# A change to a kernel

A Trainium2 kernel in raw Bass. Each change is traced through the code before it is run; then its result is given, and at the end why.

## The inputs

From the reference program:

~~~python
D_MODEL = 2048
BATCH = 1
SEQ = 512
DEPTH = 2
DEC_BATCH = 8
DEC_SEQ = 8
PAST_LEN = 1024
PAGE_SIZE = 128
N_A_LAYERS = DEPTH // 2
N_B_LAYERS = DEPTH - N_A_LAYERS
D_CONV = D_MODEL
CONV_WIDTH = 3
N_HEADS = 16
Q_LORA_RANK = 512
KV_LORA_RANK = 512
QK_NOPE_DIM = 128
QK_ROPE_DIM = 64
V_HEAD_DIM = 128
D_ATTN = N_HEADS * V_HEAD_DIM
SOFTMAX_SCALE = (QK_NOPE_DIM + QK_ROPE_DIM) ** -0.5
ROPE_THETA = 10000.0
RMS_EPS = 1e-6
Q_BLOCK = 128
kernel_name = "yoco_shortconv_mla_step"
_drawn_inputs = setup_inputs
def setup_inputs(seed: int = 0) -> dict:
    key = jax.random.key(seed)
    ks = jax.random.split(key, 26)
    f32 = jnp.float32
    n_pages = PAST_LEN // PAGE_SIZE
    n_used = DEC_BATCH * n_pages
    n_pool = n_used + max(1, n_used // 4)
    nrm = lambda k, shape, s: jax.random.normal(k, shape, f32) * s
    page_table = jax.random.permutation(ks[0], n_pool)[:n_used].reshape(DEC_BATCH, n_pages).astype(jnp.int32)
    return {
        'x_prompt': nrm(ks[1], (BATCH, SEQ, D_MODEL), 1.0),
        'x_sample': nrm(ks[2], (DEC_BATCH, DEC_SEQ, D_MODEL), 1.0),
        'state_conv': nrm(ks[3], (N_A_LAYERS, DEC_BATCH, CONV_WIDTH - 1, D_CONV), 1.0),
        'cache_ckv': nrm(ks[4], (n_pool, PAGE_SIZE, KV_LORA_RANK), 1.0),
        'cache_kpe': nrm(ks[5], (n_pool, PAGE_SIZE, QK_ROPE_DIM), 1.0),
        'page_table': page_table,
        'c_prompt': nrm(ks[6], (BATCH, D_MODEL), 1.0),
        'c_sample': nrm(ks[7], (DEC_BATCH, D_MODEL), 1.0),
        'w_ada': nrm(ks[8], (DEPTH, D_MODEL, 3 * D_MODEL), 0.5 * D_MODEL ** -0.5),
        'b_ada': nrm(ks[9], (DEPTH, 3 * D_MODEL), 0.02),
        'g_pre': 1.0 + nrm(ks[10], (DEPTH, D_MODEL), 0.02),
        'g_post': 1.0 + nrm(ks[11], (DEPTH, D_MODEL), 0.02),
        'conv_w_in': nrm(ks[12], (N_A_LAYERS, D_MODEL, 4 * D_CONV), D_MODEL ** -0.5),
        'conv_w': nrm(ks[13], (N_A_LAYERS, CONV_WIDTH, D_CONV), CONV_WIDTH ** -0.5),
        'conv_w_out': nrm(ks[14], (N_A_LAYERS, D_CONV, D_MODEL), D_CONV ** -0.5),
        'kv_g_in': 1.0 + nrm(ks[15], (D_MODEL,), 0.02),
        'kv_w_down': nrm(ks[16], (D_MODEL, KV_LORA_RANK + QK_ROPE_DIM), D_MODEL ** -0.5),
        'kv_g_latent': 1.0 + nrm(ks[17], (KV_LORA_RANK,), 0.02),
        'kv_w_up': nrm(ks[18], (KV_LORA_RANK, N_HEADS, QK_NOPE_DIM + V_HEAD_DIM), KV_LORA_RANK ** -0.5),
        'mla_w_in': nrm(ks[19], (N_B_LAYERS, D_MODEL, Q_LORA_RANK + D_ATTN), D_MODEL ** -0.5),
        'mla_g_q': 1.0 + nrm(ks[20], (N_B_LAYERS, Q_LORA_RANK), 0.02),
        'mla_w_uq': nrm(ks[21], (N_B_LAYERS, Q_LORA_RANK, N_HEADS * (QK_NOPE_DIM + QK_ROPE_DIM)), Q_LORA_RANK ** -0.5),
        'mla_w_out': nrm(ks[22], (N_B_LAYERS, D_ATTN, D_MODEL), D_ATTN ** -0.5),
    }
def setup_inputs(seed=0):
    import zlib
    import numpy as np
    out = dict(_drawn_inputs(seed))
    spreads = {}
    factors = {'g_post': 7.071, 'kv_g_in': 2.749, 'kv_g_latent': 2.977, 'mla_g_q': 8.0}
    for name, (base, spread) in spreads.items():
        noise = np.random.default_rng([zlib.crc32(name.encode()), seed]).standard_normal(out[name].shape)
        drawn = base * np.exp(spread * noise) if base else spread * noise
        out[name] = __import__('jax').numpy.asarray(drawn.astype(out[name].dtype))
    for name, factor in factors.items():
        out[name] = (out[name] * factor).astype(out[name].dtype)
    return out
~~~

## The kernel

This version passes the check below. Parts that the changes do not touch are left out, as marked.

~~~python
from contextlib import ExitStack
import numpy as np
import concourse.bass as bass
from concourse import mybir
F32 = mybir.dt.float32
F32R = mybir.dt.float32r
I32 = mybir.dt.int32
ALU = mybir.AluOpType
ACT = mybir.ActivationFunctionType
AX = mybir.AxisListType
P = 128
D = 2048
KT = D // P
TP = 512
NB, NS = 8, 8
TS = NB * NS
T = TP + TS
HALF = T // 2
H = 16
R = 512
CT = R // P
NOPE, ROPE, VD = 128, 64, 128
RH = ROPE // 2
# ... lines 24 to 26 left out
BEGUN = 1
SCALE = (NOPE + ROPE) ** -0.5
# ... lines 29 to 31 left out
QT = TP // P
SO_BEGUN = G
CH = 1024
CH3 = 2 * 3 * P
CH2 = 2 * 2 * P
HK = KT // 2
PROD = 7
UNITS = 2 * KT - 1
RING = 6
FIRST8 = 40
NM = NB + 1
# ... lines 43 to 49 stand in the diff
PAIRS = KT // 2
W_PAIR = W_PLAIN + 4
W_KV = W_PAIR + PROD * (PAIRS - 1)
S_KV = W_PRE + 4 * (UNITS + PAIRS)
RAW_TURNS = W_PRE // 2 + UNITS + 2 + PAIRS - 1
PART_TURNS = 16 * (W_PRE // 2)
A21_TURNS = 16 * (FIRST8 // 8)
W_MLA = W_KV + W_THREE + 2 + 1
W_GATE = W_MLA + 2 * CT
GATES_BEFORE = 3
W_MIX = W_GATE + 4 * GATES_BEFORE
W_REST = W_MIX + 5 * (H // G)
W_GRP = W_MLA + 2 * (CT + H) + H // G
W_OUT = W_GRP + 6 * (H // G)
W_PAIR2 = W_OUT + 4
S_PAIRS = (W_PRE + 4 * UNITS, W_OUT + S_KV - W_KV)
RAW_BEFORE = [[W_PRE // 2 + UNITS + 2] * 2,
              [RAW_TURNS + len([c for c in range(W_KV, W_PAIR2) if c % 2 == s]) for s in range(2)]]
# ... lines 68 to 71 left out
for _name, _w in (("bada", 96), ("gpre", 2 * KT), ("gpost", 2 * KT), ("gin", KT), ("glat", CT), ("gq", CT),
                  ("cw", 3 * KT), ("c", KT * 32), ("state", KT * NB * 2), ("ident", P), ("ones", P),
# ... lines 74 to 78 left out
class Chunk:
    def __init__(self, c, k=0, i=None):
        self.c, self.k, self.i = c, k, i
    def __add__(self, d):
        return Chunk(self.c + d, self.k, self.i)
    def at(self, d=0):
        return self.c + d if self.i is None else self.i * self.k + (self.c + d)
    @property
    def slot(self):
        return self.c % 2
    def turns(self):
        first = self.c // 2 + 1 if self.c < W_PRE else (self.c - W_KV) // 2 + (RAW_TURNS + 1)
        return first if self.i is None else self.i * (self.k // 2) + first
    def src(self):
        return self.at() if self.c < W_PRE else self.at(S_KV - W_KV)
def build(nc, wstream, adastream, x_in, small_in, cos_in, sin_in, pages, ptab, wk_in, wv_in,
          y_out, cst_out, ckv_out, kpe_out, rope_park, y_park):
    with ExitStack() as ctx:
# ... lines 97 to 100 left out
        def at(name, off, shape, dt=F32):
            n = int(np.prod(shape[1:]))
            assert off + n <= arena_floats, (name, off + n)
            return nc.alloc_sbuf_tensor_at(name, shape, dt, offset=base + 4 * off)
# ... lines 105 to 109 left out
        def sem(name):
            return ctx.enter_context(nc.semaphore(name))
        xo = place(KT * T)
        X = at("x_residual", xo, [P, KT * T])
        TL = at("t_lo", xo, [P, KT, 2, HALF], F32R)
        QA = at("q_latent", xo, [P, CT * T])
# ... lines 116 to 125 left out
        B1 = at("tiles", bo, [P, KT * T])
# ... lines 127 to 131 left out
        WH = at("w_hi", place(2 * CH), [P, 2, CH], F32R)
        WL = at("w_lo", place(2 * CH), [P, 2, CH], F32R)
        po = place(2 * KT * T)
        OH = at("operand_hi", po, [P, KT * T], F32R)
        OL = at("operand_lo", po + KT * T, [P, KT * T], F32R)
# ... lines 137 to 162 left out
        MOD = at("mod", mo, [P, 96, NM])
# ... lines 164 to 166 left out
        AT = at("mod_scale", place(KT * NM), [P, KT, NM])
# ... lines 168 to 173 left out
        R0 = at("rstd0", ro, [P, T])
# ... lines 175 to 207 left out
        PS = ctx.enter_context(nc.psum_tensor("ps", [P, 8, 512], F32))
# ... lines 209 to 212 left out
        def pair(p, rows=P):
            return PS[0:rows, 2 * p:2 * p + 2, 0:HALF]
        def tile_pairs(ap):
            return ap.rearrange("p (k a n) -> p k a n", a=2, n=T)
        def halves(ap):
            return ap.rearrange("p (a n) -> p a n", a=2)
# ... lines 219 to 235 left out
        def pair_raw(y, q, slot):
            return 16 * (RAW_BEFORE[y][slot] + q)
# ... lines 238 to 243 left out
        def toks(ap):
            return ap.rearrange("p (b t) -> p b t", b=NB)
        raw_landed = [sem(f"raw_landed{i}") for i in range(2)]
        w_hi_ready, w_lo_ready, w_used = sem("w_hi_ready"), sem("w_lo_ready"), sem("w_used")
# ... lines 248 to 255 left out
        ada_used, ada_turned, mod_done = sem("ada_used"), sem("ada_turned"), sem("mod_done")
        silu_c, stat_done = sem("silu_c"), sem("stat_done")
        var_ready, root_ready = sem("var_ready"), sem("root_ready")
        cols_made, col_roots, col_rstd = sem("cols_made"), sem("col_roots"), sem("col_rstd")
        rstd_out = sem("rstd_out")
        xsq_ready, xsq_used = [sem(f"xsq_ready{i}") for i in range(2)], [sem(f"xsq_used{i}") for i in range(2)]
        h_raw, h_hi, h_ready = sem("h_raw"), sem("h_hi"), sem("h_ready")
        u_done, z_ready, gate_done = sem("u_done"), sem("z_ready"), sem("gate_done")
        y_hi, y_ready, gain_ready = sem("y_hi"), sem("y_ready"), sem("gain_ready")
        co = {k: [sem(f"co_{k}{i}") for i in range(2)] for k in ("sq", "sq_used", "evac", "scaled")}
        x1_ready, x1sq, x1sq_used = sem("x1_ready"), [sem(f"x1sq{i}") for i in range(2)], [sem(f"x1sq_used{i}") for i in range(2)]
        xg_hi, xg_ready, x_parked = sem("xg_hi"), sem("xg_ready"), sem("x_parked")
# ... lines 268 to 273 stand in the diff
        qn_raw, latents_hi, latents_ready = sem("qn_raw"), sem("latents_hi"), sem("latents_ready")
        rope_evac = sem("rope_evac")
        rope_turned, rope_hi, rope_lo = sem("rope_turned"), sem("rope_hi"), sem("rope_lo")
        rope_parked = [sem(f"rope_parked{i}") for i in range(2)]
        qpe_landed = sem("qpe_landed")
        ckvs_ready, ckv_stored = sem("ckvs_ready"), sem("ckv_stored")
        q_hi, q_lo, k_hi, k_lo = sem("q_hi"), sem("q_lo"), sem("k_hi"), sem("k_lo")
        wk_landed = [sem(f"wk_landed{i}") for i in range(G)]
        v_evac = sem("v_evac")
        qlat_done, qlat_evac = sem("qlat_done"), sem("qlat_evac")
        score_done, bias_ready, exp_done, p_ready = sem("score_done"), sem("bias_ready"), sem("exp_done"), sem("p_ready")
# ... lines 285 to 299 left out
        def _(sp):
            def load_w(n, width=CH):
                if n.i is not None or n.c >= 2:
                    sp.wait_ge(w_lo_ready, n.at(-1))
                src = wstream[bass.ds(n.src(), 1), :, 0:width].rearrange("a p n -> p (a n)")
                sp.dma_start(WR[:, n.slot, 0:width], src).then_inc(raw_landed[n.slot], 16)
            def load_ada(blk, j, dst, landed):
                src = adastream[bass.ds(blk, 1), bass.ds(j, 1), :, :].rearrange("a b p n -> p (a b n)")
                sp.dma_start(dst, src).then_inc(landed, 16)
            sp.dma_start(SM[:, :], small_in).then_inc(small_landed, 16)
            for q in range(4):
                w = KT * T // 4
                sp.dma_start(X[:, q * w:(q + 1) * w], x_in[:, q * w:(q + 1) * w]).then_inc(x_landed[q], 16)
            sp.dma_start(PTB[:, :], ptab).then_inc(tables_landed, 16)
            def load_part(unit, part, dst, landed):
                sp.dma_start(dst, wstream[bass.ds(unit * 4 + (W_PRE + part), 1), :, :].rearrange("a p n -> p (a n)")).then_inc(landed, 16)
            load_w(Chunk(0), CH2)
            load_w(Chunk(1), CH2)
            for i in range(ADA0):
                for j in range(8):
                    c = 8 * i + j
                    slot = ring_slot[c]
                    if ring_turn[c] > 1:
                        sp.wait_ge(ada_used, max(d for d in range(c) if ring_slot[d] == slot) + 1)
# ... lines 324 to 332 left out
            for part, dst, landed in ((0, RA11, raw_landed[0]), (1, RA12, raw_landed[1])):
                sp.wait_ge(w_lo_ready, W_PRE - 1 + part)
# ... lines 335 to 345 left out
            def park_y(m):
                sp.wait_ge(gate_done, m + 1)
                for a in range(2):
                    sp.dma_start(y_park[:, bass.ds(m * T + a * HALF, HALF)], Y[a][:, :]).then_inc(y_parked, 16)
            def unit_loads(m, u):
# ... lines 351 to 357 left out
                sp.wait_ge(w_lo_ready, operand(m, u, 4).at(1))
                load_part(unit + 1, 2, RA21[:, :], a21_landed)
                sp.wait_ge(w_lo_ready, operand(m, u, 5).at(1))
# ... lines 361 to 363 left out
                sp.wait_ge(w_lo_ready, operand(m, u, 6).at(1))
# ... lines 365 to 375 left out
            for q, idx in enumerate((1, 2, 4)):
# ... lines 377 to 384 left out
                sp.dma_start(B1[:, 4 * q * T:4 * (q + 1) * T], y_park[:, 4 * q * T:4 * (q + 1) * T]).then_inc(x_landed[q], 16)
            sp.wait_ge(w_lo_ready, operand(m, 0, 5).at(1))
# ... lines 387 to 389 left out
            sp.wait_ge(w_lo_ready, operand(m, 0, 6).at(1))
            load_part(UNITS + 1, 3, RA22[:, :], a22_landed)
            sp.wait_ge(w_used, operand(m, 0, 6).at(1))
            sp.dma_start(B1[:, 12 * T:15 * T], y_park[:, 12 * T:15 * T]).then_inc(x_landed[3], 16)
            for i, (unit, part) in enumerate(((UNITS, 1), (UNITS, 3), (UNITS + 1, 0), (UNITS + 1, 1))):
                sp.wait_ge(w_lo_ready, W_PLAIN + i + 1)
# ... lines 396 to 410 left out
            def x_back(g):
                c = slice(4 * g * T, 4 * (g + 1) * T)
                sp.dma_start(X[:, c], x_in[:, c]).then_inc(x_landed[g], 16)
            def b1_back(first, end):
                c = slice(first * T, end * T)
                sp.dma_start(B1[:, c], y_park[:, c]).then_inc(x_landed[first // 4], 16)
            def pair_loads(y, q):
                n = pair_unit(y, q)[0]
                if q < PAIRS - 1:
# ... lines 420 to 423 left out
                    sp.wait_ge(w_lo_ready, pair_operand(y, q, 4).at(1))
                    load_pair(y, q + 1, 2, RA21[:, :], a21_landed)
                    sp.wait_ge(w_lo_ready, pair_operand(y, q, 5).at(1))
                    load_pair(y, q + 1, 1, RA12, raw_landed[1])
                    park_pair(y, q - 1)
                    sp.wait_ge(w_lo_ready, pair_operand(y, q, 6).at(1))
# ... lines 430 to 450 left out
            for n in range(W_KV + 2, W_MLA + 2):
                load_w(Chunk(n))
                if n == W_MLA:
                    sp.wait_ge(x1_ready, KT)
                    sp.dma_start(y_out, X[:, :]).then_inc(x_parked, 16)
# ... lines 456 to 473 left out
            sp.dma_start(kpe_out, KPE[0:ROPE, :]).then_inc(stored, 16)
# ... lines 475 to 562 left out
        def _(pool):
            def rest(n, width=CH):
                pool.wait_ge(w_hi_ready, n.at(1))
                pool.tensor_tensor(WL[:, n.slot, 0:width], WR[:, n.slot, 0:width], WH[:, n.slot, 0:width].bitcast(F32),
                                   ALU.subtract).then_inc(w_lo_ready, 1)
# ... lines 568 to 582 left out
        def _(pe):
            def tile(n, p, ready=None, each=None, hi=OH, lo=OL, kts=KT, cols=P, split=2):
                per = kts // split
                last = None
                for q in range(split):
                    c = n + q
                    pe.wait_ge(w_hi_ready, c.at(1))
                    for kk in range(per):
                        k = q * per + kk
                        if each:
                            each(k)
                        if ready:
                            pe.wait_ge(ready, k + 1)
                        for a in range(2):
                            for x in (hi, lo):
                                pe.matmul(PS[0:cols, 2 * p + a, 0:HALF], WH[:, c.slot, kk * cols:(kk + 1) * cols],
                                          x[:, k * T + a * HALF:k * T + (a + 1) * HALF],
                                          start=(k == 0 and x is hi), stop=False)
                    pe.wait_ge(w_lo_ready, c.at(1))
                    for kk in range(per):
                        k = q * per + kk
                        for a in range(2):
                            last = pe.matmul(PS[0:cols, 2 * p + a, 0:HALF], WL[:, c.slot, kk * cols:(kk + 1) * cols],
                                             hi[:, k * T + a * HALF:k * T + (a + 1) * HALF],
                                             start=False, stop=(k == kts - 1))
                    last.then_inc(w_used, 1)
# ... lines 609 to 625 left out
            def ada_chunk(j, slot, turns, bank, third=False):
                pe.wait_ge(ada_landed[slot], turns * 16)
# ... lines 628 to 635 left out
            def two_tiles(n, i):
                for w in (WH, WL):
                    pe.wait_ge(w_hi_ready if w is WH else w_lo_ready, n.at(1))
# ... lines 639 to 651 left out
            def product(c, hi, lo, bank, first, last):
                pe.wait_ge(w_hi_ready, c.at(1))
# ... lines 654 to 657 left out
                pe.wait_ge(w_lo_ready, c.at(1))
# ... lines 659 to 668 left out
            def unit(m, u, mods):
                n = 2 * m + u
                a, b, c = (0, 1, 2) if u else (3, 4, 5)
                def modulation(slot):
                    for j in mods[slot]:
                        if j == 0:
                            pe.wait_ge(ada_turned, m + ADA0)
                        slot = j % 3
# ... lines 677 to 711 left out
            def column_sums(added, n):
                for s in added:
                    pe.wait_ge(s, n + BEGUN)
                for a in range(2):
                    last = pe.matmul(PS[:, 6 + a, 0:HALF], small("ones"), ACC[:, a * HALF:(a + 1) * HALF],
                                     start=True, stop=True)
                last.then_inc(stat_done, 1)
            def column_rstd(added, n, use):
                for s in added:
                    pe.wait_ge(s, n + BEGUN)
# ... lines 722 to 729 left out
            def add_squares(ready, used, k, n):
                pe.wait_ge(ready[k % 2], k // 2 + 1)
# ... lines 732 to 735 left out
            pe.sem_inc(pv_done, BEGUN)
# ... lines 737 to 757 left out
            def plain_part(c, banks, blocks, first, split, ready):
                pe.wait_ge(w_hi_ready, c.at(1))
                for (hi, lo), bank, halves_ready in zip(blocks, banks, ready):
                    for k in range(HK):
                        if k % (HK // 2) == 0:
                            pe.wait_ge(split, halves_ready[k // (HK // 2)])
# ... lines 764 to 766 left out
                pe.wait_ge(w_lo_ready, c.at(1))
# ... lines 768 to 775 left out
            def plain_pair(first, split):
# ... lines 777 to 779 left out
                plain_part(first + 2, (0, 1), (B21, B22), False, split, late)
                plain_part(first + 3, (2, 7), (B21, B22), False, split, late)
# ... lines 782 to 785 left out
            def pair_products(y, q):
# ... lines 787 to 791 left out
                elif q == 2:
                    for j in range(2):
                        pe.wait_ge((co, wo)[y]["evac"][j], 1 + BEGUN)
                else:
                    pe.wait_ge((co, wo)[y]["evac"][0], q - 1 + BEGUN)
# ... lines 797 to 814 left out
                if q == 1:
                    pe.wait_ge(t_lo, 10 + 4 * y)
                product(pair_operand(y, q, 6), *U_4, b, False, True)
            for q in range(1, PAIRS):
                pair_products(0, q)
            column_rstd(co["sq_used"], PAIRS, 1)
            pe.wait_ge(part_evac, evacuated(UNITS - 2 + PAIRS, "c21"))
            for j in range(2):
                pe.wait_ge(co["evac"][j], KT // 2 + BEGUN)
            for i in range(W_THREE):
                three_tiles(Chunk(W_KV + i), i, xg_ready, each=lambda k: add_squares(x1sq, x1sq_used, k, KT))
# ... lines 826 to 837 stand in the diff
                    tile(n + 2 * j, j)
            for j in range(2):
                pe.wait_ge(qa_evac[j], CT // 2 + BEGUN)
            gate_tiles(0, Chunk(W_MLA + 2 * CT))
            column_sums(qa_sq_used, CT // 2)
            for i in range(1, GATES_BEFORE):
                gate_tiles(i, Chunk(W_GATE + 4 * i))
            def rope_tiles(g, n):
                if g:
                    pe.wait_ge(rope_evac, g)
                pe.wait_ge(w_hi_ready, n.at(1))
                for w in (WH, WL):
                    if w is WL:
                        pe.wait_ge(w_lo_ready, n.at(1))
                    for k in range(CT):
                        for p in range(2):
                            for a in range(2):
                                for x in (QNH, QNL) if w is WH else (QNH,):
                                    last = pe.matmul(PS[:, 4 + 2 * p + a, 0:HALF],
                                                     w[:, n.slot, k * 256 + p * P:k * 256 + (p + 1) * P],
                                                     x[:, k * T + a * HALF:k * T + (a + 1) * HALF],
                                                     start=(w is WH and k == 0 and x is QNH),
                                                     stop=(w is WL and k == CT - 1))
# ... lines 861 to 867 left out
            for j in range(2):
                pe.wait_ge(z1_evac[j], H // 2 + BEGUN)
            pe.wait_ge(rope_evac, H // G)
            with pe.Fori(0, H // G) as g:
                n = Chunk(W_GRP, 6, g)
                def key_tiles(nn, c):
                    pe.wait_ge(w_hi_ready, nn.at(1))
                    for w in (WH, WL):
                        if w is WL:
                            pe.wait_ge(w_lo_ready, nn.at(1))
                        for jj in range(2):
                            for k in range(CT):
                                for x in (CKH, CKL) if w is WH else (CKH,):
                                    last = pe.matmul(PS[:, 2 * c + jj, :], w[:, nn.slot, k * 256 + jj * P:k * 256 + (jj + 1) * P],
                                                     x[:, k * TP:(k + 1) * TP], start=(w is WH and k == 0 and x is CKH),
                                                     stop=(w is WL and k == CT - 1))
                    last.then_inc(w_used, 1)
                def value_tiles(nn, c):
                    pe.wait_ge(w_hi_ready, nn.at(1))
                    for w in (WH, WL):
                        if w is WL:
                            pe.wait_ge(w_lo_ready, nn.at(1))
# ... lines 890 to 898 left out
                def query_tiles(nn, c):
                    pe.wait_ge(w_hi_ready, nn.at(1))
                    for w in (WH, WL):
                        if w is WL:
                            pe.wait_ge(w_lo_ready, nn.at(1))
# ... lines 904 to 950 left out
                def values(j):
                    pe.wait_ge(o_done, g * G + (j + BEGUN))
# ... lines 953 to 961 left out
                pe.wait_ge(qlat_evac, g * G + BEGUN)
                query_tiles(n, 0)
                pe.wait_ge(o_done, g * G + BEGUN)
# ... lines 965 to 988 left out
            def sample_scores(b, first):
# ... lines 990 to 999 left out
                if not first:
                    pe.wait_ge(olt_evac, b + (BEGUN - 1))
# ... lines 1002 to 1004 left out
            def sample_turn(b):
# ... lines 1006 to 1011 left out
                pe.transpose(PS[0:NS, 6, 0:P], PRS[:, PAST:PAST + NS], ident).then_inc(str_done, 1)
# ... lines 1013 to 1029 left out
            pe.wait_ge(qlat_evac, H + BEGUN)
            pe.wait_ge(o_done, H + BEGUN)
# ... lines 1032 to 1057 left out
        def _(act):
            def round_w(n, width=CH):
                if n.i is not None or n.c >= 2:
                    act.wait_ge(w_used, n.at(-1))
                act.wait_ge(raw_landed[n.slot], n.turns() * 16)
                act.activation(WH[:, n.slot, 0:width], WR[:, n.slot, 0:width], ACT.Copy).then_inc(w_hi_ready, 1)
# ... lines 1064 to 1066 left out
            def root(k, reg):
                act.wait_ge(var_ready, k)
                r = RS[(reg - 1) % 2]
                act.activation(r[:, :], r[:, :], ACT.Sqrt).then_inc(root_ready, 1)
            for s in (*co["evac"], *wo["evac"], *qa_evac, *z1_evac):
                act.sem_inc(s, BEGUN)
            act.wait_ge(small_landed, 16)
            act.activation(small("c"), small("c"), ACT.Silu).then_inc(silu_c, 1)
            for k in range(KT):
# ... lines 1076 to 1079 left out
                act.activation(TT[k % 2][:, :], X[:, k * T:(k + 1) * T], ACT.Square).then_inc(xsq_ready[k % 2], 1)
            root(1, 1)
            def split_high(kh, a, h, done):
                lo = h * (HK // 2)
                dst = part_block(OH, kh, a, lo, HK // 2) if (kh, a) != (0, 1) else BH[:, lo:lo + HK // 2, :]
                act.activation(dst, part_block(B1, kh, a, lo, HK // 2), ACT.Copy).then_inc(done, 1)
# ... lines 1086 to 1092 left out
            def round_plain(i):
# ... lines 1094 to 1096 left out
                act.activation(WH[:, c.slot, :], WR[:, i % 2, :], ACT.Copy).then_inc(w_hi_ready, 1)
            def blocks(kh, a, lo=0, n=HK):
                return X[:, :].rearrange("p (k a n) -> p k a n", a=2, n=HALF)[:, HK * kh + lo:HK * kh + lo + n, a, :]
            def mixed_hi(kind, kh, a, raw, lo=0, n=HK):
                act.wait_ge(t_raw, raw)
                act.activation(TH[:, kind, lo:lo + n, :], blocks(kh, a, lo, n), ACT.Copy).then_inc(t_hi, 1)
            def round_part(c, raw, ready, count):
                act.wait_ge(ready, count)
                act.wait_ge(w_used, c.at(-1))
                act.activation(WH[:, c.slot, :], raw, ACT.Copy).then_inc(w_hi_ready, 1)
            for i in range(W_PRE):
                round_w(Chunk(i), CH2)
                for k in (2 * i, 2 * i + 1):
                    act.wait_ge(h_raw, k + 1)
                    act.activation(OH[:, k * T:(k + 1) * T], X[:, k * T:(k + 1) * T], ACT.Copy).then_inc(h_hi, 1)
# ... lines 1112 to 1117 left out
            def unit(m, u, first=False, last=False):
# ... lines 1119 to 1132 left out
                act.activation(P1[v][:, :], PS[:, a, 0:HALF], ACT.Copy).then_inc(part_copied, 1)
# ... lines 1134 to 1139 left out
                act.activation(P5[v][:, :], PS[:, c, 0:HALF], ACT.Copy).then_inc(part_copied, 1)
# ... lines 1141 to 1173 left out
            def mixed_out(kind, kh, a, raw):
                act.wait_ge(t_raw, raw)
                act.activation(TH2[:, kind, :, :], part_block(B1, kh, a), ACT.Copy).then_inc(t_hi, 1)
# ... lines 1177 to 1186 left out
            def pair_square(y, q, j, a):
# ... lines 1188 to 1195 left out
                act.wait_ge((co, wo)[y]["sq_used"][j], q + BEGUN)
# ... lines 1197 to 1217 left out
            def pair_rounds(y, q):
# ... lines 1219 to 1227 left out
                act.activation(P1[v][:, :], PS[:, a, 0:HALF], ACT.Copy).then_inc(part_copied, 1)
# ... lines 1229 to 1233 left out
                act.activation(P5[v][:, :], PS[:, c, 0:HALF], ACT.Copy).then_inc(part_copied, 1)
# ... lines 1235 to 1240 left out
            def pair_stage(y):
# ... lines 1242 to 1246 left out
                if y == 0:
                    round_w(Chunk(W_KV))
# ... lines 1249 to 1252 left out
                if y == 0:
                    round_w(Chunk(W_KV + 1))
            pair_stage(0)
            column_root(1)
            act.wait_ge(cols_made, 2)
            act.activation(halves(R1[:, :]), PS[:, 6:8, 0:HALF], ACT.Copy).then_inc(rstd_out, 1)
            for k in range(KT):
                act.wait_ge(x1_ready, k + 1)
                if k >= 2:
                    act.wait_ge(x1sq_used[k % 2], k // 2)
                act.activation(TT[k % 2][:, :], X[:, k * T:(k + 1) * T], ACT.Square).then_inc(x1sq[k % 2], 1)
                act.activation(OH[:, k * T:(k + 1) * T], X[:, k * T:(k + 1) * T], ACT.Copy, scale=small("gin", k, 1)).then_inc(xg_hi, 1)
# ... lines 1265 to 1304 stand in the diff
                    if between and j == 0:
                        between()
                    round_w(n + (2 * j + 1))
                    dst = B1[:, i * (2 * T) + j * T:i * (2 * T) + (j + 1) * T]
                    act.activation(halves(dst), pair(j), ACT.Silu).then_inc(z1_evac[j], 1)
            gate_tiles(0, Chunk(W_MLA + 2 * CT + 2))
            root(4, 5)
            for k in range(CT):
                act.wait_ge(qn_raw, k + 1)
                act.activation(QNH[:, k * T:(k + 1) * T], QA[:, k * T:(k + 1) * T], ACT.Copy).then_inc(latents_hi, 1)
            def rope_high(g):
                act.wait_ge(rope_turned, g + 1)
                for t in (0, 2):
                    act.activation(RSP[t + 1][:, :], ROT[t][:, 0:TP], ACT.Copy, scale=SCALE).then_inc(rope_hi, 1)
            for i in range(1, GATES_BEFORE):
                gate_tiles(i, Chunk(W_GATE + 4 * i + 2))
            for g in range(H // G):
                gate_tiles(GATES_BEFORE + g, Chunk(W_MIX + 5 * g + 2), (lambda: rope_high(g - 1)) if g else None)
                round_w(rope_chunk(g) + 2)
# ... lines 1324 to 1328 left out
            for k in range(CT):
                act.activation(CKH[:, k * TP:(k + 1) * TP], CKV[:, k * T:k * T + TP], ACT.Copy).then_inc(latents_hi, 1)
            act.wait_ge(latents_ready, CT)
            act.wait_ge(kpe_ready, 1)
            for r in range(2):
                act.activation(KHH[r * ROPE:(r + 1) * ROPE, :], KPE[0:ROPE, 0:TP], ACT.Copy).then_inc(latents_hi, 1)
            with act.Fori(0, H // G) as g:
                n = Chunk(W_GRP + 2, 6, g)
                act.wait_ge(ckv_stored, 16)
                for c in range(2):
                    round_w(n + c)
                    for jj in range(2):
                        h = 2 * c + jj
                        act.activation(halves(QNHI[:, h, :]), pair(h), ACT.Copy, scale=SCALE)
                        act.activation(QNS[:, h, :], PS[:, 2 * h + 1, HALF - P:HALF], ACT.Copy).then_inc(q_hi, 1)
                for c in range(2):
                    round_w(n + (2 + c))
                    for jj in range(2):
                        j = 2 * c + jj
                        act.activation(KTH[:, j * TP:(j + 1) * TP], PS[:, j, :], ACT.Copy).then_inc(k_hi, 1)
# ... lines 1349 to 1356 left out
                def evac(j):
                    for c in range(3):
                        w = 4 * P if c < 2 else 2 * P
                        act.wait_ge(tr_done, g * 12 + (3 * j + c + 1))
                        act.activation(PT[:, 4 * c * P:4 * c * P + w], PS[:, 4 + c, 0:w], ACT.Copy).then_inc(pt_evac, 1)
# ... lines 1362 to 1366 left out
                for t in range(QT):
                    act.activation(V[:, t, :], PS[:, 4 + t, :], ACT.Copy).then_inc(v_evac, 1)
# ... lines 1369 to 1382 left out
            def sample_probs(b):
                act.wait_ge(str_done, b * 3 + 2)
                act.activation(PTS[:, 4 * P:8 * P], PS[:, 5, :], ACT.Copy).then_inc(spt_a, 1)
            def sample_out(b):
                act.wait_ge(s_norm, b + 1)
                act.wait_ge(spv_done, b + 1)
                act.activation(OLS[:, :], PS[:, 7, :], ACT.Copy, scale=MX[:, 12:13]).then_inc(ols_ready, 1)
# ... lines 1390 to 1409 left out
        def _(dve):
            steps = [0, None]
            def step(ins):
                ins.then_inc(dve_step, 1)
                steps[0] += 1
                if steps[1] is None:
                    dve.wait_ge(dve_step, steps[0])
                else:
                    i, per, first = steps[1]
                    dve.wait_ge(dve_step, (i - first) * per + steps[0] if first else i * per + steps[0])
# ... lines 1420 to 1429 left out
            def rstd(k, n, reg):
                r = RS[(reg - 1) % 2]
                dve.wait_ge(stat_done, k)
                dve.tensor_scalar(halves(r[:, :]), PS[:, 6:8, 0:HALF], 1.0 / n, EPS, ALU.mult, ALU.add).then_inc(var_ready, 1)
# ... lines 1434 to 1442 left out
            def mod_bias(n, dst, bias):
                dve.wait_ge(ada_turned, n)
                dve.tensor_tensor(dst, TURN[:, :, 0:NM].rearrange("p (a k) n -> p a k n", a=2) if len(dst.shape) == 4 else TURN[:, :, 0:NM],
                                  bias, ALU.add).then_inc(mod_done, 1)
# ... lines 1447 to 1450 left out
            def modulate(tile, k, shift, raw, prompt=True):
                if prompt:
                    t = tile[:, 0:TP]
                    dve.tensor_scalar(t, t, AT[:, k, 0:1], MOD[:, shift + k, 0:1], ALU.mult, ALU.add)
                s = toks(tile[:, TP:T])
                step(dve.tensor_tensor(s, s, AT[:, k, 1:NM].unsqueeze(2).broadcast_to([P, NB, NS]), ALU.mult))
                dve.tensor_tensor(s, s, MOD[:, shift + k, 1:NM].unsqueeze(2).broadcast_to([P, NB, NS]), ALU.add).then_inc(raw, 1)
            def rest(k, hi_done, n, ready):
                dve.wait_ge(hi_done, n)
                c = slice(k * T, (k + 1) * T)
                dve.tensor_tensor(OL[:, c], B1[:, c], OH[:, c].bitcast(F32), ALU.subtract).then_inc(ready, 1)
            for s in (*co["sq_used"], *wo["sq_used"], *qa_sq_used, kv_sq_used, qlat_evac, o_done, olt_evac):
                dve.sem_inc(s, BEGUN)
# ... lines 1464 to 1467 left out
            def mix(out, x, y, lo, n):
                dve.tensor_tensor(blocks(X, *out, lo, n), blocks(X, *x, lo, n), blocks(X, *y, lo, n), ALU.subtract).then_inc(t_raw, 1)
# ... lines 1470 to 1486 left out
            def part_lo(c, raw):
                dve.wait_ge(w_hi_ready, c.at(1))
                dve.tensor_tensor(WL[:, c.slot, :], raw, WH[:, c.slot, :].bitcast(F32), ALU.subtract).then_inc(w_lo_ready, 1)
# ... lines 1490 to 1579 left out
            def unit(m, u, consume, last=False, first=False):
# ... lines 1581 to 1598 left out
                dve.tensor_tensor(C12[v][:, :], PS[:, b, 0:HALF], P1[v][:, :], ALU.add).then_inc(part_evac, 1)
# ... lines 1600 to 1606 left out
                dve.tensor_tensor(C22[v][:, :], PS[:, b, 0:HALF], P1[v][:, :], ALU.add).then_inc(part_evac, 1)
# ... lines 1608 to 1613 left out
                dve.tensor_tensor(C22[v][:, :], C22[v][:, :], P5[v][:, :], ALU.add).then_inc(part_evac, 1)
                dve.wait_ge(w_used, operand(m, u, 5).at(1))
                dve.tensor_tensor(C12[v][:, :], PS[:, c, 0:HALF], C12[v][:, :], ALU.add).then_inc(part_evac, 1)
# ... lines 1617 to 1624 left out
                dve.tensor_tensor(C21[v][:, :], PS[:, b, 0:HALF], P1[v][:, :], ALU.add).then_inc(part_evac, 1)
# ... lines 1626 to 1665 left out
            def mix_out(out, x, y):
                dve.tensor_tensor(part_block(B1, *out), part_block(B1, *x), part_block(B1, *y), ALU.subtract).then_inc(t_raw, 1)
# ... lines 1668 to 1687 left out
            def pair_add(y, q, j):
                dve.wait_ge((co, wo)[y]["sq"][j], q + 1)
                dve.tensor_tensor(ACC[:, :], ACC[:, :], SQ[j][:, :], ALU.add).then_inc((co, wo)[y]["sq_used"][j], 1)
                dve.wait_ge((co, wo)[y]["sq_used"][j], q + 1 + BEGUN)
# ... lines 1692 to 1698 left out
            def pair_samples(y, q, j):
                dve.wait_ge((co, wo)[y]["evac"][j], q + 1 + BEGUN)
                b = toks((C12, C22)[j][pair_unit(y, q)[1]][:, TP - HALF:HALF])
                dve.tensor_tensor(b, b, AT[:, 2 * q + j, 1:NM].unsqueeze(2).broadcast_to([P, NB, NS]), ALU.mult).then_inc((co, wo)[y]["scaled"][j], 1)
            def pair_sums(y, q):
# ... lines 1704 to 1724 left out
                dve.tensor_tensor(C12[v][:, :], PS[:, b, 0:HALF], P1[v][:, :], ALU.add).then_inc(part_evac, 1)
# ... lines 1726 to 1732 left out
                dve.tensor_tensor(C22[v][:, :], PS[:, b, 0:HALF], P1[v][:, :], ALU.add).then_inc(part_evac, 1)
# ... lines 1734 to 1736 left out
                dve.tensor_tensor(C22[v][:, :], C22[v][:, :], P5[v][:, :], ALU.add).then_inc(part_evac, 1)
                dve.wait_ge(w_used, pair_operand(y, q, 5).at(1))
                dve.tensor_tensor(C12[v][:, :], PS[:, c, 0:HALF], C12[v][:, :], ALU.add).then_inc(part_evac, 1)
# ... lines 1740 to 1746 left out
                dve.tensor_tensor(C21[v][:, :], PS[:, b, 0:HALF], P1[v][:, :], ALU.add).then_inc(part_evac, 1)
# ... lines 1748 to 1755 left out
            def residual(r, which, s, before, ready, end=None):
                for j in range(2):
                    dve.wait_ge(s["scaled"][j], KT // 2)
                def add(n):
                    c = slice(which[n] * T, (which[n] + 1) * T)
                    dve.wait_ge(normed, before + n + 1)
                    dve.tensor_tensor(X[:, c], X[:, c], B1[:, c], ALU.add).then_inc(ready, 1)
                    if end:
                        end(n)
                for n, t in enumerate(which):
                    if t % 4 == 0:
                        dve.wait_ge(x_landed[t // 4], 64 if t < 12 else 80)
                    c = slice(t * T, (t + 1) * T)
                    dve.tensor_tensor(halves(B1[:, c]), halves(B1[:, c]), r, ALU.mult).then_inc(normed, 1)
                    if n:
                        add(n - 1)
                add(len(which) - 1)
            def rest_xg(t):
                if t:
                    c = slice((t - 1) * T, t * T)
# ... lines 1776 to 1778 left out
                    dve.scalar_tensor_tensor(out=OL[:, c], in0=X[:, c], scalar=small("gin", t - 1, 1), in1=OH[:, c].bitcast(F32),
                                             op0=ALU.mult, op1=ALU.subtract).then_inc(xg_ready, 1)
            column_rstd(1)
            dve.wait_ge(rstd_out, 1)
            residual(halves(R1[:, :]), range(KT), co, 0, x1_ready, rest_xg)
            rest_xg(KT)
            scale_table(48 + KT, ("gpre", KT), 1.0)
            step(dve.memset(ACC[:, :], 0.0))
            rstd(2, D, 3)
            def latent(t):
                dve.tensor_tensor(halves(CKV[:, t * T:(t + 1) * T]), pair(t), halves(R0[:, :]), ALU.mult).then_inc(kv_evac, 1)
            def latent_square(t):
                dve.wait_ge(kv_sq, t + 1)
                dve.tensor_tensor(ACC[:, :], ACC[:, :], TT[t % 2][:, :], ALU.add).then_inc(kv_sq_used, 1)
                dve.wait_ge(kv_sq_used, t + 1 + BEGUN)
# ... lines 1794 to 1821 stand in the diff
                dve.scalar_tensor_tensor(out=c, in0=c, scalar=small("glat", t, 1), in1=R1[:, :],
                                         op0=ALU.mult, op1=ALU.mult).then_inc(ckv_ready, 1)
            step(dve.tensor_tensor(ACC[0:RH, :], KPE[RH:ROPE, :], SIN[RH:ROPE, :], ALU.mult))
            step(dve.tensor_tensor(ACC[RH:ROPE, :], KPE[0:RH, :], SIN[0:RH, :], ALU.mult))
            step(dve.tensor_tensor(KPE[0:ROPE, :], KPE[0:ROPE, :], COS[0:ROPE, :], ALU.mult))
            step(dve.tensor_tensor(KPE[0:RH, :], KPE[0:RH, :], ACC[0:RH, :], ALU.subtract))
            step(dve.tensor_tensor(KPE[RH:ROPE, :], KPE[RH:ROPE, :], ACC[RH:ROPE, :], ALU.add))
            dve.wait_ge(dve_step, steps[0])
            dve.sem_inc(kpe_ready, 1)
            step(dve.memset(ACC[:, :], 0.0))
            def qa_squares(i):
                for j in range(2):
                    dve.wait_ge(qa_sq[j], i + 1)
                    dve.tensor_tensor(ACC[:, :], ACC[:, :], TT[j][:, :], ALU.add).then_inc(qa_sq_used[j], 1)
                    dve.wait_ge(qa_sq_used[j], i + 1 + BEGUN)
            loop(0, CT // 2, 0, qa_squares)
            rstd(4, R, 5)
            for j in range(2):
                dve.wait_ge(qa_evac[j], CT // 2 + BEGUN)
            for k in range(CT):
                c = QA[:, k * T:(k + 1) * T]
                dve.scalar_tensor_tensor(out=c, in0=c, scalar=small("gq", k, 1), in1=R0[:, :],
                                         op0=ALU.mult, op1=ALU.mult).then_inc(qn_raw, 1)
            for k in range(CT):
                c = slice(k * T, (k + 1) * T)
                dve.wait_ge(latents_hi, k + 1)
                dve.tensor_tensor(QNL[:, c], QA[:, c], QNH[:, c].bitcast(F32), ALU.subtract).then_inc(latents_ready, 1)
            a1, a2, b1, b2 = ROT
            for g in range(H // G):
# ... lines 1851 to 1853 left out
                for dst, p, tab in ((a1, 0, COS), (a2, 1, SIN), (b1, 1, COS)):
                    dve.tensor_tensor(halves(dst[:, :]), pair(2 + p), halves(tab[:, :]), ALU.mult)
                dve.tensor_tensor(halves(b2[:, :]), pair(2), halves(SIN[:, :]), ALU.mult).then_inc(rope_evac, 1)
                dve.wait_ge(rope_evac, g + 1)
                dve.tensor_tensor(a1[:, :], a1[:, :], a2[:, :], ALU.subtract)
                dve.tensor_tensor(b1[:, :], b1[:, :], b2[:, :], ALU.add).then_inc(rope_turned, 1)
                dve.wait_ge(rope_turned, g + 1)
                for j in range(G):
                    r = slice(RH * j, RH * j + RH)
                    copy(QPE_EARLY[0:RH, :, G * g + j, :], toks(a1[r, TP:T]))
                    copy(QPE_EARLY[RH:ROPE, :, G * g + j, :], toks(b1[r, TP:T]))
# ... lines 1865 to 1880 left out
            dve.tensor_tensor(KL0[0:ROPE, :], KPE[0:ROPE, 0:TP], KHH[0:ROPE, :].bitcast(F32), ALU.subtract).then_inc(latents_ready, 1)
            def group(g):
                def maxima(j):
                    for i in range(QT):
# ... lines 1885 to 1889 left out
                        dve.tensor_reduce(MX[:, 4 + i:5 + i], PS[:, i, 0:(i + 1) * P], AX.X, ALU.max, negate=True).then_inc(bias_ready, 1)
# ... lines 1891 to 1898 left out
                def out(j):
                    dve.wait_ge(pv_done, g * G + (j + 1 + BEGUN))
                    o = B1[:, bass.ds(g * (G * T) + j * T, TP)]
                    dve.tensor_tensor(o, PS[:, 7, :], o, ALU.mult).then_inc(o_done, 1)
                def sample_query(j):
# ... lines 1904 to 1906 left out
                    copy(dst, src.rearrange("p k (b t) -> p k b t", b=NB)).then_inc(qlat_evac, 1)
                for h in range(G):
                    dve.wait_ge(q_hi, g * G + (h + 1))
                    dve.scalar_tensor_tensor(out=halves(QNLO[:, h, :]), in0=pair(h), scalar=SCALE,
                                             in1=halves(QNHI[:, h, :].bitcast(F32)), op0=ALU.mult, op1=ALU.subtract).then_inc(q_lo, 1)
# ... lines 1912 to 1926 left out
            for j in range(2):
                dve.wait_ge(z1_evac[j], H // 2 + BEGUN)
# ... lines 1929 to 1931 left out
            def sample_prepare(b, first):
# ... lines 1933 to 1937 left out
                copy(PGB[:, 2, 0:CT * P].rearrange("p (k n) -> p k n", k=CT)[:, :, 0:NS],
                     CKVS[:, :, bass.ds(b * NS, NS)]).then_inc(sq_ready, 1)
            def sample_maxima(b):
# ... lines 1941 to 1946 left out
                dve.tensor_scalar(MX[:, 4:5], MX[:, 3:4], -SCALE, None, ALU.mult).then_inc(s_bias, 1)
            def sample_new(b, first):
# ... lines 1949 to 1951 left out
                dve.tensor_copy(CKN[:, :], PS[0:NS, 3, :]).then_inc(new_evac, 1)
            def sample_probs(b, first):
# ... lines 1954 to 1961 left out
                dve.tensor_copy(PTN[:, :], PS[0:NS, 6, 0:P]).then_inc(spt_v, 1)
# ... lines 1963 to 1981 left out
            def sample_gate(i):
                for s in range(G):
                    dve.wait_ge(so_done, i * G + (s + 1))
                    o = toks(B1[:, bass.ds(i * (G * T) + (s * T + TP), TS)])
                    mine = toks(PS[:, 4 + s, 0:P])[:, :, s % 2 * NS:(s % 2 + 1) * NS]
                    dve.tensor_tensor(o, mine, o, ALU.mult).then_inc(so_evac, 1)
# ... lines 1988 to 2003 left out
            def add(t):
                dve.wait_ge(out_normed, t + 1)
                x = X1_ODD[:, t // 2, :]
                dve.tensor_tensor(x, x, B1[:, t * T:(t + 1) * T], ALU.add).then_inc(yout_ready, 1)
            for t in range(KT):
# ... lines 2009 to 2014 left out
                else:
                    dve.wait_ge(wo["evac"][t % 2], t // 2 + 1 + BEGUN)
# ... lines 2017 to 2024 left out
def kernel(x_prompt, x_sample, state_conv, cache_ckv, cache_kpe, page_table, c_prompt, c_sample,
# ... lines 2026 to 2035 left out
    def tiles(a):
# ... lines 2037 to 2056 left out
    before = W_MIX - W_MLA
# ... lines 2058 to 2082 left out
        np.eye(P, dtype=np.float32), np.ones((P, P), np.float32), mask, mask8], axis=1)
# ... lines 2084 to 2114 left out
~~~

## The check

Each version is built for the chip and then run in the instruction-level simulator with its race detector on. The run must end, and the outputs must be finite and agree with the reference within bounds. A version can fail by a data race, a semaphore race, a deadlock, NaN or inf, wrong values, a read of memory that it has not written, or a refusal by the build. The simulator fills memory that was never written with NaN and refuses most reads of bytes that still belong to an earlier tile.

## Change 1, to the kernel above

~~~diff
--- before.py
+++ after.py
@@ -43,7 +43,7 @@
 AT4 = 4
 RG = 32
 ADA0 = 2 * KT // AT4
-AHEAD = 4
+HG = 4
 W_THREE = KT // 2
 W_PRE = KT // 2
 W_PLAIN = W_PRE + PROD * UNITS
@@ -268,6 +268,7 @@
         kv_evac, kv_sq, kv_sq_used = sem("kv_evac"), sem("kv_sq"), sem("kv_sq_used")
         h1_normed, h1_prompt_done = sem("h1_normed"), sem("h1_prompt_done")
         h1_raw, h1_hi, h1_ready = sem("h1_raw"), sem("h1_hi"), sem("h1_ready")
+        xg_read = sem("xg_read")
         ckv_ready, kpe_ready = sem("ckv_ready"), sem("kpe_ready")
         qa_sq, qa_sq_used, qa_evac = ([sem(f"{k}{i}") for i in range(2)] for k in ("qa_sq", "qa_sq_used", "qa_evac"))
         z1_evac = [sem(f"z1_evac{i}") for i in range(2)]
@@ -826,12 +827,22 @@
             pe.wait_ge(var_ready, 2)
             tile(Chunk(W_KV + W_THREE), 3)
             pe.wait_ge(kv_evac, 3)
-            tile(Chunk(W_KV + W_THREE + 2), 2, cols=ROPE, split=1)
-            column_sums([kv_sq_used], CT)
-            with pe.Fori(0, CT // 2) as i:
+            n = Chunk(W_KV + W_THREE + 2)
+            pe.wait_ge(w_hi_ready, n.at(1))
+            pe.wait_ge(w_lo_ready, n.at(1))
+            for k in range(KT):
+                for a in range(2):
+                    for w, x in ((WH, OH), (WH, OL), (WL, OH)):
+                        last = pe.matmul(PS[0:ROPE, 4 + a, 0:HALF], w[:, n.slot, k * ROPE:(k + 1) * ROPE],
+                                         x[:, k * T + a * HALF:k * T + (a + 1) * HALF],
+                                         start=(k == 0 and w is WH and x is OH), stop=(k == KT - 1 and w is WL))
+                last.then_inc(xg_read if k < KT - 1 else w_used, 1)
+            for i in range(CT // 2):
                 for j in range(2):
                     pe.wait_ge(qa_evac[j], i + BEGUN)
-                    tile(Chunk(W_MLA + 2 * j, 4, i), j, ready=h1_ready if j == 0 else None)
+                    tile(Chunk(W_MLA + 4 * i + 2 * j), j, ready=h1_ready if i == j == 0 else None)
+                if i == 0:
+                    column_sums([kv_sq_used], CT)
             def gate_tiles(i, n):
                 for j in range(2):
                     pe.wait_ge(z1_evac[j], i + BEGUN)
@@ -1265,40 +1276,48 @@
                 if k % 2 and k >= 3:
                     round_w(Chunk(W_KV + k // 2 + 1))
             root(2, 3)
-            def h1_prompt(tiles):
-                for k in tiles:
-                    act.wait_ge(h1_normed, k + 1)
+            def h1_prompt(q):
+                act.wait_ge(h1_normed, q + 1)
+                for k in range(HG * q, HG * q + HG):
                     h = B1[:, k * T:k * T + TP]
                     act.activation(h, h, ACT.Identity, bias=MOD[:, 48 + k, 0:1], scale=AT[:, k, 0:1]).then_inc(h1_prompt_done, 1)
+            def h1_high(q):
+                act.wait_ge(h1_raw, q + 1)
+                for k in range(HG * q, HG * q + HG):
+                    act.wait_ge(h1_prompt_done, k + 1)
+                    if k < KT - 1:
+                        act.wait_ge(xg_read, k + 1)
+                    else:
+                        act.wait_ge(w_used, W_MLA)
+                    act.activation(OH[:, k * T:(k + 1) * T], B1[:, k * T:(k + 1) * T], ACT.Copy).then_inc(h1_hi, 1)
+            round_w(Chunk(W_KV + W_THREE + 1))
+            round_w(Chunk(W_KV + W_THREE + 2))
+            h1_prompt(0)
+            round_w(Chunk(W_MLA))
+            h1_prompt(1)
+            h1_high(0)
+            h1_prompt(2)
+            h1_high(1)
+            h1_prompt(3)
+            h1_high(2)
+            h1_high(3)
+            round_w(Chunk(W_MLA + 1))
             for t in range(CT):
-                if t < 3:
-                    round_w(Chunk(W_KV + W_THREE + 1 + t))
                 act.wait_ge(kv_evac, t + 1)
                 if t >= 2:
                     act.wait_ge(kv_sq_used, t - 1 + BEGUN)
                 act.activation(TT[t % 2][:, :], CKV[:, t * T:(t + 1) * T], ACT.Square).then_inc(kv_sq, 1)
-                if t == 2:
-                    h1_prompt(range(6))
-            h1_prompt(range(6, KT - AHEAD))
-            round_w(Chunk(W_MLA + 1))
-            act.wait_ge(w_used, W_MLA)
-            for k in range(KT):
-                if k < AHEAD:
-                    h1_prompt([KT - AHEAD + k])
-                act.wait_ge(h1_raw, k + 1)
-                act.wait_ge(h1_prompt_done, k + 1)
-                act.activation(OH[:, k * T:(k + 1) * T], B1[:, k * T:(k + 1) * T], ACT.Copy).then_inc(h1_hi, 1)
-            root(3, 4)
             act.wait_ge(x_parked, 16)
-            act.wait_ge(h1_raw, KT)
-            with act.Fori(0, CT // 2) as i:
-                n = Chunk(W_MLA + 2, 4, i)
+            for i in range(CT // 2):
+                n = Chunk(W_MLA + 2 + 4 * i)
                 for j in range(2):
                     round_w(n + 2 * j)
                     round_w(n + (2 * j + 1))
                     act.wait_ge(qa_sq_used[j], i + BEGUN)
                     act.activation(halves(TT[j][:, :]), pair(j), ACT.Square).then_inc(qa_sq[j], 1)
-                    act.activation(halves(QA[:, bass.ds(i * (2 * T) + j * T, T)]), pair(j), ACT.Copy).then_inc(qa_evac[j], 1)
+                    act.activation(halves(QA[:, (2 * i + j) * T:(2 * i + j + 1) * T]), pair(j), ACT.Copy).then_inc(qa_evac[j], 1)
+                if i == 0:
+                    root(3, 4)
             def gate_tiles(i, n, between=None):
                 for j in range(2):
                     round_w(n + 2 * j)
@@ -1794,28 +1813,27 @@
             dve.wait_ge(w_used, W_KV + W_THREE)
             for t in range(3):
                 latent(t)
-            def h1(k):
-                c = slice(k * T, (k + 1) * T)
-                dve.tensor_tensor(B1[:, c], X[:, c], R0[:, :], ALU.mult).then_inc(h1_normed, 1)
-                dve.wait_ge(h1_normed, k + 1)
-                modulate(B1[:, c], k, 48, h1_raw, prompt=False)
-            for k in range(KT - AHEAD):
-                h1(k)
-                if k < 3:
-                    latent_square(k)
-                if k == 6:
-                    dve.wait_ge(w_used, W_KV + W_THREE + 2)
-                    latent(3)
-                if k == 8:
-                    latent_square(3)
+            def h1(q):
+                tiles = B1[:, HG * q * T:HG * (q + 1) * T].rearrange("p (k n) -> p k n", n=T)
+                x = X[:, HG * q * T:HG * (q + 1) * T].rearrange("p (k n) -> p k n", n=T)
+                dve.tensor_tensor(tiles, x, R0[:, :].unsqueeze(1).broadcast_to([P, HG, T]), ALU.mult).then_inc(h1_normed, 1)
+                dve.wait_ge(h1_normed, q + 1)
+                samples = tiles[:, :, TP:T].rearrange("p k (b t) -> p k b t", b=NB)
+                def mine(table, k0):
+                    return table[:, k0 + HG * q:k0 + HG * (q + 1), 1:NM].unsqueeze(3).broadcast_to([P, HG, NB, NS])
+                step(dve.tensor_tensor(samples, samples, mine(AT, 0), ALU.mult))
+                dve.tensor_tensor(samples, samples, mine(MOD, 48), ALU.add).then_inc(h1_raw, 1)
+            for q in range(KT // HG):
+                h1(q)
+            for k in range(KT):
+                rest(k, h1_hi, k + 1, h1_ready)
+            latent(3)
+            for t in range(CT):
+                latent_square(t)
             dve.wait_ge(w_used, W_MLA)
             dve.wait_ge(tables_landed, 48)
             dve.tensor_tensor(halves(KPE[0:ROPE, :]), pair(2, ROPE), halves(R0[0:ROPE, :]), ALU.mult).then_inc(kv_evac, 1)
             dve.wait_ge(kv_evac, CT + 1)
-            for k in range(KT):
-                if k < AHEAD:
-                    h1(KT - AHEAD + k)
-                rest(k, h1_hi, k + 1, h1_ready)
             rstd(3, R, 4)
             for t in range(CT):
                 c = CKV[:, t * T:(t + 1) * T]
~~~

### Trace

1. The hunks, in order.
 - Constants: `AHEAD` goes and `HG = 4` comes.
 - Semaphores: `xg_read` is new.
 - PE: the `cols=ROPE` tile is written out k by k into banks 4 and 5. The query latent loop is unrolled. `column_sums([kv_sq_used], CT)` moves behind the two tiles of i = 0.
 - ACT: `h1_prompt` takes groups of four, and `h1_high` is new. The `round_w` calls for W_KV+9 to W_MLA+1 are reordered. The four squares into `TT` come after them. `root(3, 4)` moves from before the query latent loop to the end of its i = 0 trip.
 - DVE: `h1(q)` handles four tiles at once. All sixteen `rest` calls come next, then `latent(3)`, then four `latent_square`.

2. Chunk counts. W_THREE = 8, so W_MLA = W_KV+11. The rope chunk is W_KV+10, and its use brings `w_used` to W_MLA. `round_w` runs for W_KV+8 in the earlier loop (k = 15 gives 15//2+1 = 8), then W_KV+9, +10, W_MLA and W_MLA+1. Each chunk appears once, in order. `round_w(Chunk(W_MLA))` waits for `w_used` W_MLA-1, which both halves of tile 3 give, and it writes the slot opposite the rope chunk. `round_w(Chunk(W_MLA + 1))` waits for W_MLA, the rope chunk's own end. The weight ring holds.

3. The written-out rope tile. It waits for `w_hi_ready` and `w_lo_ready` at W_MLA, so both slot halves are ready. At k = 0 the start flag falls on the first WH/OH matmul in bank 4 and again in bank 5; the stop flag comes at k = 15 with WL. The weight slice is 64 wide, and 16*64 = 1024 = CH. `latent(2)` left banks 4 and 5 before `kv_evac` 3. `xg_read` climbs 1 to 15 for k = 0 to 14, and k = 15 increments `w_used`. Values and semaphore totals are right.

4. Can `h1_high` overwrite an operand still being read? At k = 0 it waits for `xg_read` 1, and at k = 7 for 8. At k = 15 it waits for `w_used` W_MLA. The Trainium skill's TensorE page states that matmuls complete in program order, so one increment on a tile's last matmul also covers its OL reads. DVE's `rest(k, h1_hi, k + 1, h1_ready)` writes OL after `h1_hi` k+1, which follows the same wait. This is closed.

5. Grouped `h1` on DVE. `tiles` is [P,4,576] and R0 is broadcast with step 0. Samples are [P,4,8,8], and the tables give steps 9, 1, 0: three free dims. `mod_bias` already passes a three-free-dim operand to `tensor_tensor`. For q = 0 the tables cover 0:4 and 48:52; for q = 3 they cover 12:16 and 60:64. ACT's prompt columns 0:512 and DVE's sample columns 512:576 of each tile are disjoint bytes, though they interleave. `h1_high(q)` waits for `h1_raw` q+1 and for `h1_prompt_done`, so both parts are finished.

6. Does the new order deadlock? DVE's `rest(0)` needs `h1_hi` 1, which needs `h1_normed` 2 and `xg_read` 1. All four `h1` calls precede it on DVE, and PE's rope tile needs only `kv_evac` 3 and chunks already rounded. After `h1_hi` 16, DVE runs `latent(3)`, ACT passes `kv_evac` 4, and the squares alternate. PE's `column_sums([kv_sq_used], CT)` follows tiles W_MLA and W_MLA+2. ACT rounds W_MLA+2 to W_MLA+5 before `root(3, 4)`, with no wait there on a statistic. No cycle appears in the printed waits.

7. Banks 6 and 7. `latent(3)` reads pair 3, and `column_sums` overwrites it after `kv_sq_used` reaches 4+BEGUN = 5. That is after DVE's `latent_square(3)`, itself behind `latent(3)`. The pair is safe. Query tiles write pairs 0 and 1, read out before `kv_evac` 3.

8. What went with the moved `root(3, 4)`? Formerly it waited for `var_ready` 3 before any query square. That value comes after `stat_done` 3, hence after all four `latent_square` reads of `TT`. Now the first query square, `act.activation(halves(TT[j][:, :]), pair(j), ACT.Square)`, runs before it. The question is whether DVE has finished with `TT[0]`.

9. The counts on `TT`. ACT writes tile 2's square to `TT[0]` and tile 3's to `TT[1]`. Its last wait, at t = 3, is `kv_sq_used` >= 3-1+1 = 3. The semaphore starts at 1, so 3 means only `latent_square(0)` and `(1)` are done. `latent_square(2)` still has to read `TT[0]` and `latent_square(3)` still has to read `TT[1]`.

10. The waits between that point and the query square at i = 0, j = 0.
 - `x_parked` 16 comes from a store of X that needs only `x1_ready`.
 - `round_w(W_MLA + 2)` and `(W_MLA + 3)` need `w_used` W_MLA+1 and W_MLA+2, from PE's tile W_MLA. That tile needs `h1_ready` up to 16, and DVE issues those increments before `latent(3)` and before every `latent_square`.
 - `qa_sq_used[0]` >= BEGUN is met by DVE's initial increment.
 - `raw_landed` depends on `w_lo_ready`, from the pool subtraction.
 None of these follows `latent_square(2)`.

11. Could PE close it indirectly? PE waits for `kv_sq_used` 5 only in `column_sums`, after both i = 0 tiles. For j = 1, ACT needs `w_used` W_MLA+4, from the second tile, which is also before that wait. So ACT's write of `TT[1]` is equally unordered with `latent_square(3)`. PE can finish tile W_MLA while DVE is still adding, since neither waits for the other.

12. Weighing. Two ACT writes, to `TT[0]` and `TT[1]`, have no ordering against DVE's reads of tiles 2 and 3 squares. The missing edge is structural whatever the timing, and a race detector is expected to report it. Wrong sums would be only a later consequence. Everything else traced closes, so the forecast is a data race on `TT` at the first query square.

Verdict before the run: it fails with a data race (chance of passing: 5 in 100).

### Result

The version failed with a data race.

~~~text
RaceCondition: Single-core race (core 0)
WRITE(tmp1_114) without proper synchronization with prior op READ(tmp1_114) which is DVE instruction #1160, but this WRITE is only synchronized with DVE instructions through #1159.
Prior Instruction I-13980 : DVE TensorTensor wait:S[kv_sq]>=3 out=[dt.float32@acc_116_set:[[576, 128], [1, 576]]] in=[dt.float32@acc_116_set:[[576, 128], [1, 576]], dt.float32@tmp1_114_set:[[576, 128], [1, 576]]] op=AluOpType.add  update:S[kv_sq_used]++1
Current Instruction I-11885 : ACT Activation wait:S[qa_sq_used0]>=1 out=[dt.float32@tmp1_114_set:[[576, 128], [1, 576]]] in=[dt.float32@ps_set:[[4096, 128], [512, 2], [1, 288]], 0, 1, 0] func=ActivationFunctionType.Square  update:S[qa_sq0]++1
~~~

## Trying a fix

Steps 8 to 11 found this. `kv_sq>=3` marks DVE #1160 as `latent_square(2)` reading `TT[0]` (`tmp1_114`). `qa_sq_used0>=1` marks ACT's first query square, ordered only through #1159. The repair must supply `kv_sq_used` 4 for `TT[0]` and 5 for `TT[1]`.

~~~diff
--- before.py
+++ after.py
@@ -1314,4 +1314,6 @@
                     round_w(n + 2 * j)
                     round_w(n + (2 * j + 1))
+                    if i == 0:
+                        act.wait_ge(kv_sq_used, CT - 1 + j + BEGUN)
                     act.wait_ge(qa_sq_used[j], i + BEGUN)
                     act.activation(halves(TT[j][:, :]), pair(j), ACT.Square).then_inc(qa_sq[j], 1)
~~~

The waits for 4 and 5 put both query squares behind `latent_square(2)` and `latent_square(3)`. DVE needs only `kv_sq` 3 and 4 there, which ACT has already issued, so no cycle arises. Increment 5 is ordered after increment 4 by DVE's own wait, so the count 4 is safe. The moved `root(3, 4)` and the overlay of `QA` on `X` could still hide a fault, but their printed waits close. Chance of passing: 88 in 100.

The patched version passed the check.

The run confirms the added wait in the simulator; the patched version was not run on a chip. The patch cures the fault: `kv_sq_used` 4 and 5 are exactly the counts of the last latent-square reads of `TT[0]` and `TT[1]`, so it adds no more order than needed. Each of the two query squares now waits for the read of its own buffer only, so the first may still run beside `latent_square(3)`. The rest of the change is kept. No run tested the j = 1 wait alone.

## Why change 1 failed

The deciding rule is in the Trainium skill's architecture page: engines run in parallel and synchronise only through semaphores.

In the passing kernel `root(3, 4)` preceded every query square. Its `var_ready` 3 follows `stat_done` 3, behind PE's wait for all four latent squares to be added.

On a chip the same edge is missing, so `ACC`, and with it the latent statistic, could be wrong. Whether PE's long tile would hide it in practice is not run.

The trace in hindsight. The real cause was reached. Steps 8 to 10 decided it.

Step 10 is false in "a store of X that needs only `x1_ready`". On SP the store also stands behind `load_w(Chunk(n))` for n = W_MLA, which waits for `w_lo_ready` W_MLA-1. That wait does not follow `latent_square(2)` either, so the finding stands.

The message confirms the pair on `TT[0]`. The pair on `TT[1]` in step 11 is not named by it and not run alone; the patched version waits for 5 there, so it lacks that fault. The pass also clears the grouped operands and the wait cycle of steps 5 and 6 in the simulator.

To carry over. When a wait on a statistic moves past the next user of its scratch buffers, list the reads it had ordered. Then recount the last direct wait on those reads, including any initial increment of the semaphore.
